# A change to a kernel

A Trainium2 kernel in raw Bass. Each change is traced through the code before it is run; then its result is given, and at the end why.

## The inputs

From the reference program:

~~~python
D_MODEL = 1024
BATCH = 1
SEQ = 256
DEPTH = 1
DEC_BATCH = 8
DEC_SEQ = 1
PAST_LEN = 256
PAGE_SIZE = 128
N_HEADS = 16
N_KV_HEADS = 8
HEAD_DIM = 64
ATT_WIDTH = N_HEADS * HEAD_DIM
KV_WIDTH = N_KV_HEADS * HEAD_DIM
Q_BLOCK = 128
FORGET_BIAS_INIT = 3.0
SSM_EXPAND = 2
D_INNER = SSM_EXPAND * D_MODEL
SSM_HEAD_DIM = 64
SSM_HEADS = D_INNER // SSM_HEAD_DIM
SSM_GROUPS = 4
D_STATE = 128
CONV_WIDTH = 4
CONV_DIM = D_INNER + 2 * SSM_GROUPS * D_STATE
SSD_CHUNK = 128
N_EXPERTS = 16
N_EXPERT_GROUPS = 4
EXPERTS_PER_GROUP = N_EXPERTS // N_EXPERT_GROUPS
TOP_K = 2
D_FF_EXPERT = D_MODEL // 2
IN_SIZES = (ATT_WIDTH, KV_WIDTH, KV_WIDTH, N_HEADS, D_INNER, CONV_DIM, SSM_HEADS, D_MODEL, D_MODEL)
IN_DIM = ATT_WIDTH + 2 * KV_WIDTH + N_HEADS + D_INNER + CONV_DIM + SSM_HEADS + 2 * D_MODEL
EPS = 1e-6
kernel_name = 'fox_ssd_gated_moe_adaln_decode_step'
~~~

The reference program's inputs, by name, type and shape:

~~~text
x_prompt: float32 [1, 256, 1024]
x_sample: float32 [8, 1, 1024]
cache_k: float32 [1, 20, 128, 8, 64]
cache_v: float32 [1, 20, 128, 8, 64]
cache_logf: float32 [1, 20, 128, 16]
state_ssm: float32 [1, 8, 32, 64, 128]
state_conv: float32 [1, 8, 3, 3072]
page_table: int32 [8, 2]
c_prompt: float32 [1, 1024]
c_sample: float32 [8, 1024]
w_mod: float32 [1, 1024, 6144]
b_mod: float32 [1, 6144]
g_norm1: float32 [1, 1024]
g_norm2: float32 [1, 1024]
w_in: float32 [1, 1024, 9264]
b_f: float32 [1, 16]
g_q: float32 [1, 64]
g_k: float32 [1, 64]
conv_w: float32 [1, 4, 3072]
conv_b: float32 [1, 3072]
dt_bias: float32 [1, 32]
a_log: float32 [1, 32]
d_skip: float32 [1, 32]
g_ssm: float32 [1, 2048]
w_pa: float32 [1, 1024, 1024]
w_pb: float32 [1, 2048, 1024]
w_o: float32 [1, 1024, 1024]
w_router: float32 [1024, 16]
b_router: float32 [16]
w_gate: float32 [1, 16, 1024, 512]
w_up: float32 [1, 16, 1024, 512]
w_down: float32 [1, 16, 512, 1024]
~~~

## The kernel

This version passes the check below. Parts that the changes do not touch are left out, as marked.

~~~python
import concourse.bass as bass
from concourse import mybir
from contextlib import ExitStack
F32 = mybir.dt.float32
BF16 = mybir.dt.bfloat16
I32 = mybir.dt.int32
ALU = mybir.AluOpType
ACT = mybir.ActivationFunctionType
AX = mybir.AxisListType
D = 1024
NP, NS = 256, 8
T = NP + NS
NC = NS + 1
KD = D // 128
NH, NKV, HD = 16, 8, 64
PAGE, NPG = 128, 2
KVW = NKV * HD
DI, SH, SG, NST = 2048, 32, 4, 128
CD = DI + 2 * SG * NST
NCB = CD // 128
NXB = DI // 128
HB = SH + NH
NE, EPG, NG, FF = 16, 4, 4, 512
EPS = 1e-6
COL_K, COL_V, COL_F = D, D + KVW, D + 2 * KVW
COL_Z = COL_F + NH
COL_X = COL_Z + DI
COL_DT = COL_X + CD
COL_G = COL_DT + SH
IN_DIM = COL_G + 2 * D
TOK = [(0, 128), (128, 128), (256, NS)]
SW = 256
SLOT = KD * SW
NSLOT = 6
NBANK = 7
BLK = 64
XW = 3 + NP + 4 * NS
XO = XW - 3
def build(nc, t):
    ctx = ExitStack()
    with ctx:
        def sb(name, shape, dt=F32):
            return ctx.enter_context(nc.sbuf_tensor(name, shape, dt))
        def sem(name):
            return ctx.enter_context(nc.semaphore(name))
        ring = sb("weight_ring", [128, NSLOT * SLOT])
        xT = sb("x_residual", [128, KD, T])
        hT = sb("h_normed", [128, KD, T])
        modT = sb("modulation", [128, 6 * KD, NC])
        gsc = sb("norm_gain", [128, KD, NC])
        ident = sb("identity", [128, 128])
        nident = sb("neg_identity", [HB, HB])
        ntri = sb("neg_triangle", [128, 3 * 128 + 1])
        cmask = sb("causal_mask", [128, 384])
        triu = sb("upper_triangle", [128, 128])
        onesf = sb("ones", [128, 128])
        blk = sb("head_blocks", [128, 128])
        striu = sb("strict_upper", [128, 128], BF16)
        onesb = sb("ones_bf", [128, 128], BF16)
        bm8 = sb("sample_rows", [NS, 128])
        bm2 = sb("sample_cols", [128, NS])
        iota = sb("slot_numbers", [128, BLK])
        w16 = sb("first_weights", [128, NE])
        thr = sb("round_limits", [1, 4])
        epsc = sb("eps_col", [128, 1])
        vec = sb("vectors", [128, 200])
        gqk = sb("qk_gain", [128, 2])
        hcol = sb("head_cols", [HB, 4])
        brow = sb("router_bias", [1, NE])
        cT = sb("cond_T", [128, KD, 32])
        wfd = sb("w_forget_dt", [128, KD, HB])
        wr = sb("w_router_sb", [128, KD, NE])
        pgs = sb("pages", [1, NS * NPG], I32)
        rs = sb("rstd", [128, 4, T])
        attT = sb("att_T", [128, KD, T])
        u = sb("conv_out", [128, NCB, T])
        cw = sb("conv_work", [128, 2 * XW + 2 * XO])
        xa = cw[:, 0:2 * XW].rearrange("p (s k) -> p s k", s=2)
        cacc = cw[:, 2 * XW:2 * XW + 2 * XO].rearrange("p (s k) -> p s k", s=2)
        tails = sb("conv_tails", [128, NCB, 27])
        yq = sb("y_T", [128, 4228])
        yT = yq[:, 0:NXB * T].rearrange("p (c t) -> p c t", c=NXB)
        fd = sb("dt_logf", [HB, T])
        acsT = sb("cums", [HB, NP])
        ex = sb("expand_in", [SH, 2 * NS + 1])
        tokc = sb("token_cols", [128, 7 * 32])
        lft = sb("logf_tok", [128, 3, NH])
        exo = sb("expanded", [128, NXB, 2 * NS + 1])
        sm2 = sb("small", [128, 64])
        fdw_all = sb("head_work", [128, 3, T])
        fdw = fdw_all[0:HB]
        tokrow = fdw_all[:, 0, :]
        mrow = sb("mod_rows", [128, SW])
        stT = sb("conv_states", [128, NCB, 24])
        zsS = sb("z_samples", [128, NXB, NS])
        ARENA = 14848
        ar = sb("arena", [128, ARENA])
        at = [0]
        def part(n):
            o = at[0]
            at[0] += n
            assert at[0] <= ARENA, at[0]
            return ar[:, o:o + n]
# ... lines 104 to 125 left out
        at[0] = 0
# ... lines 127 to 137 left out
        at[0] = 16 * T
# ... lines 139 to 159 left out
        def rows3(o, n=NE):
            return mr[:, o:o + 3 * n].rearrange("p (a e) -> p a e", a=3)
# ... lines 162 to 178 left out
        banks = [ctx.enter_context(nc.psum_tensor(f"bank{i}", [128, 512], F32)) for i in range(8)]
        sbank = banks[7]
        jobs = [("cT",), ("vecs",)] + [("xt", a, f) for a in range(3) for f in range(2)]
# ... lines 182 to 192 left out
        jobs += [("sp",), ("so", 0), ("sx", 0)] + [("z", i) for i in range(4)] + [("so", 1), ("sx", 1)]
        jobs += [("bs", 0), ("bs", 1), ("exp",)]
        jobs += [("bt", a) for a in range(2)]
        fill = {(0, 1): [("z", 4)], (0, 2): [("z", 5)], (0, 3): [("z", 6), ("ct", 0)], (0, 4): [("z", 7), ("ct", 1)],
                (0, 5): [("z", 8), ("ct", 2)], (0, 6): [("z", 9), ("ct", 3)], (0, 7): [("z", 10)], (1, 0): [("z", 11)],
                (1, 1): [("z", 12)], (1, 2): [("ct", 4)], (1, 3): [("z", 13)], (1, 4): [("z", 14)], (1, 5): [("ct", 5)],
                (1, 6): [("z", 15)]}
        for a in range(2):
            jobs += [("xs", a, g) for g in range(4)]
            if a == 1:
                jobs += [("s1", g) for g in range(4)]
            jobs += [("cb", a)]
            for b in range(8):
                jobs += [("ab", a, b)] + fill.get((a, b), [])
                if b >= 2:
                    jobs += [("y", a, b - 2)]
            jobs += [("y", a, 6), ("y", a, 7)]
        jobs += [("fs", i) for i in range(4)]
        merge = [("g", i) for i in range(16)] + [("pa", i) for i in range(8)]
        for g in range(SG):
            merge.insert(1 + 3 * g, ("yp", g))
        for i, j in enumerate(merge):
            if i % 3 == 2 and i // 3 < NS:
                jobs += [("ssm", i // 3)]
            jobs += [j]
        jobs += [("sw",), ("shr", 0), ("shr", 1), ("yn",)]
        jobs += [("pb", i) for i in range(8)]
        for i in range(8):
# ... lines 221 to 227 left out
        NOBANK = {"ss", "ssm", "sc", "lg"}
        bank_of, at_bank = {}, [0] * NBANK
        for n, j in enumerate([j for j in jobs + late if j[0] not in NOBANK]):
            b = n % NBANK if j not in late else (2, 3, 4, 0, 1, 5)[late.index(j)]
            at_bank[b] += 1
            bank_of[j] = (b, at_bank[b])
# ... lines 234 to 239 left out
        def slots_of(j):
            k = j[0]
            if k == "mod":
                return [("mod", 4 * j[1] + i) for i in range(4)]
            if k in ("q", "k", "v", "xbc", "z", "g"):
                base = {"q": 0, "k": COL_K, "v": COL_V, "xbc": COL_X, "z": COL_Z, "g": COL_G}[k]
                return [("in", base + SW * (j[1] // 2))]
            if k in ("pa", "o"):
                return [(k, j[1] // 2)]
            if k == "pb":
                return [(k, j[1] // 2, 0), (k, j[1] // 2, 1)]
            return []
# ... lines 252 to 259 left out
        slot_at, slot_count, arrived_at, held_by, before = {}, [0] * NSLOT, {}, {}, {}
# ... lines 261 to 282 left out
        def slot(s):
            r = slot_at[s]
            home = ring[:, r * SLOT:(r + 1) * SLOT] if r < NSLOT else \
                (attT[:].rearrange("p c t -> p (c t)")[:, 0:SLOT] if r == NSLOT else
                 u[:, 12:24, :].rearrange("p c t -> p (c t)")[:, 0:SLOT])
            return home.rearrange("p (k n) -> p k n", k=KD)
# ... lines 289 to 358 left out
        asg_ready = sem("assignment_ready")
        d21_ready = sem("top_two_difference_ready")
        rk_exp = sem("router_exp_ready")
        rk_ready = sem("ranks_ready")
        rk_shift = sem("ranks_shifted")
        sel_ready = sem("selection_ready")
        b7_filled = sem("token_id_bank_filled")
        b7_read = sem("token_id_bank_read")
        past_ready = sem("empty_places_marked")
        idx_ready = sem("token_rows_ready")
        xr_full = sem("token_rows_landed")
        selT_ready = sem("selection_T_ready")
        gate_done = sem("gate_product_done")
        up_done = sem("up_product_done")
        silu_ready = sem("gate_silu_ready")
        act_ready = sem("expert_act_ready")
        actT_done = sem("expert_act_transposed")
        actT_ready = sem("expert_act_T_copied")
        down_done = sem("down_product_done")
        out_ready = sem("expert_out_copied")
        comb_filled = sem("combined_bank_filled")
        comb_read = sem("combined_bank_read")
        xf_filled = sem("token_row_banks_filled")
        xf_read = sem("token_row_banks_read")
        samp_gated = sem("combined_samples_gated")
# ... lines 384 to 393 left out
        def stepper(eng, own):
            n = {}
            def link(ins, s=own):
                n[s.name] = n.get(s.name, 0) + 1
                ins.then_inc(s, 1)
                eng.wait_ge(s, n[s.name])
            return link
        def filled(eng, j):
            b, n = bank_of[j]
            eng.wait_ge(bank_filled[b], n)
            return banks[b]
        def release(eng, ins, j):
            b, n = bank_of[j]
            ins.then_inc(bank_read[b], 1)
            eng.wait_ge(bank_read[b], n)
        def read_out(eng, j):
            b, n = bank_of[j]
            eng.wait_ge(bank_read[b], n)
# ... lines 412 to 428 left out
        NPAIR = NE // 2
        NMS = len(mslot)
# ... lines 431 to 434 left out
        def load_no(j, kind, e):
            return 2 * turns.index((j, kind)) + e
        def moe_uses(s):
            return len(range(s, 6 * NPAIR, NMS))
        def comb_bank(c):
            return banks[(0, 1, 5, 6)[c % 4]]
        block = ctx.enter_context(nc.Block())
        @block.sync
        def _(sp):
            def load_small():
                sp.dma_start(wfd[:, :, 0:SH], win[:, :, COL_DT:COL_DT + SH]).then_inc(late_in, 16)
                sp.dma_start(wfd[:, :, SH:HB], win[:, :, COL_F:COL_F + NH]).then_inc(late_in, 16)
                sp.dma_start(wr[:], t["w_router"].rearrange("(k p) e -> p k e", p=128)).then_inc(late_in, 16)
                for h in range(2):
                    sp.dma_start(gqk[64 * h:64 * h + 64, 0:1], t["g_q"].rearrange("o d -> d o")).then_inc(late_in, 16)
                    sp.dma_start(gqk[64 * h:64 * h + 64, 1:2], t["g_k"].rearrange("o d -> d o")).then_inc(late_in, 16)
                sp.dma_start(hcol[0:SH, 0:1], t["dt_bias"].rearrange("o d -> d o")).then_inc(late_in, 16)
                sp.dma_start(hcol[SH:HB, 0:1], t["b_f"].rearrange("o d -> d o")).then_inc(late_in, 16)
                sp.dma_start(hcol[0:SH, 1:2], t["a_log"].rearrange("o d -> d o")).then_inc(late_in, 16)
                sp.dma_start(hcol[0:SH, 2:3], t["d_skip"].rearrange("o d -> d o")).then_inc(late_in, 16)
                sp.dma_start(brow[:], t["b_router"].rearrange("(o d) -> o d", o=1)).then_inc(late_in, 16)
            stored = 0
            def store_states(n):
                nonlocal stored
                while stored < n:
                    sp.wait_ge(st_new, 2 * stored + 2)
                    sp.dma_start(so_d[stored], sst[stored % 2].rearrange("p (c n) -> p c n", c=NXB))\
                      .then_inc(st_out[stored % 2], 16)
                    stored += 1
            def load_expert(n):
                (j, kind), e, s = turns[n // 2], n % 2, n % NMS
                sp.dma_start(mslot[s], (wg, wu, wdn)[kind][2 * j + e]).then_inc(moe_full[s], 16)
            def freed(n, r=0):
                j, kind = turns[n // 2]
                sp.wait_ge((gate_done, up_done, down_done)[kind],
                           (r * NPAIR + (j + 1)) * 2 if kind == 2 else r * NPAIR + (j + 1))
# ... lines 471 to 508 left out
            def filled_by(job):
                bk, use = bank_of[job]
                sp.wait_ge(bank_filled[bk], use)
# ... lines 512 to 544 left out
        def _(pool):
# ... lines 546 to 587 left out
            def page(i):
                return pool.value_load(pgs[0:1, bass.ds(i, 1)], min_val=0, max_val=ck.shape[0] - 1)
            with pool.Fori(0, NS) as b:
                for q in range(NPG):
                    pool.dma_start(lfc[:, q, bass.ds(b * NH, NH)], clf[page(b * NPG + q)]).then_inc(lf_in, 16)
            bk, use = bank_of[("xt", 2, 1)]
            pool.wait_ge(bank_filled[bk], use)
# ... lines 595 to 619 left out
            def load_state(b):
                if b >= 2:
                    pool.wait_ge(st_prod, b - 1)
                pool.dma_start(bc[b % 2], bc_d[b:b + 1, :].to_broadcast([128, 2 * SG * NST]))\
                    .then_inc(bc_full[b % 2], 16)
                if b >= 2:
                    pool.wait_ge(st_out[b % 2], 16 * (b // 2))
                pool.dma_start(sst[b % 2].rearrange("p (c n) -> p c n", c=NXB), st_d[b]).then_inc(st_full[b % 2], 16)
# ... lines 628 to 650 left out
            def high_rows(a):
                n = TOK[a][1]
                return h2tok[a][0:n].rearrange("t (k q) -> t q k", k=KD)
# ... lines 654 to 674 left out
        def _(act):
# ... lines 676 to 692 left out
            def shifted():
                act.wait_ge(h_samples, 1)
                for c in range(KD):
                    act.wait_ge(hs_ready, c + 1)
                    fn(hT[:, c, 0:NP], u[:, c, 0:NP], ACT.Identity, bias=modT[:, c, NS:NC]).then_inc(h_ready, 1)
            def conv_silu(i):
                act.wait_ge(conv_ready, i + 1)
                link(fn(u[:, i, 0:NP], cacc[:, i % 2, 0:NP], ACT.Silu))
                link(fn(u[:, i, NP:T], cacc[:, i % 2, NP + 3:XO:4], ACT.Silu), u_ready)
            for j in jobs:
                k = j[0]
                if k == "sp":
                    conv_silu(NCB - 1)
                    act.wait_ge(ss_max, 1)
                    link(fn(ps_s, sbank[:, 0:257], ACT.Exp, bias=sm2[:, 8:9], accum_out=sm2[:, 9:10]), ss_exp)
                ps = filled(act, j) if k in ("mod", "ssq", "q", "k", "qn", "kn", "v", "kt", "vt", "pt", "o2", "xbc",
                                             "sk", "sp", "so", "ct", "bs", "bt", "s1", "fs", "z", "g", "yp", "yn",
                                             "shr") or k == "hx" and j[2] == 0 else None
                if k == "mod":
                    release(act, fn(mrow[:], ps[:, 0:SW], ACT.Copy), j)
                elif k == "ssq":
                    act.wait_ge(consts, 3)
                    release(act, fn(rs[:, 0, :], ps[:, 0:T], ACT.Sqrt, bias=epsc[:], scale=1.0 / D), j)
                elif k == "fd":
                    shifted()
                    read_out(act, j)
                    link(fn(fdw[:, 0, :], fd[:], ACT.Abs))
                    link(fn(hcol[0:SH, 1:2], hcol[0:SH, 1:2], ACT.Exp))
                    link(fn(fdw[:, 0, :], fdw[:, 0, :], ACT.Exp, scale=-1.0), fd_exp)
                    act.wait_ge(fd_sp, 1)
                    for c in range(2):
                        cols = slice(128 * c, 128 * c + 128)
                        link(fn(fdw[0:SH, 1, cols], acsT[0:SH, cols], ACT.Exp,
                                bias=acsT[0:SH, 128 * c + 127:128 * c + 128], scale=-1.0))
                    link(fn(fdw[0:SH, 2, 0:128], fdw[0:SH, 2, 0:128], ACT.Exp))
                    link(fn(ex[:, NS:2 * NS], ex[:, NS:2 * NS], ACT.Exp), fd_e)
                elif k == "ft":
                    read_out(act, j)
                    act.dma_start(t["logf_prompt"].rearrange("o b (a p) h -> p (o b a) h", p=128),
                                  lft[:, 0:2, :]).then_inc(o_small, 16)
                    act.dma_start(t["logf_sample"].rearrange("o b q h -> (o b q) h"), lft[0:NS, 2, :])\
                       .then_inc(o_small, 16)
                elif k in ("q", "k"):
                    release(act, fn(qkT[:, j[1] + (8 if k == "k" else 0), :], ps[:, 0:T], ACT.Copy), j)
                elif k in ("qn", "kn"):
                    if k == "qn":
# ... lines 739 to 742 left out
                elif k in ("kt", "vt"):
                    a, (t0, n) = j[1], TOK[j[1]]
                    o, kind = (ktok[0:n, :], "k") if k == "kt" else (vtok[0:n, a, :], "v")
                    if k == "kt" and a:
                        act.wait_ge(o_k, 16 * a)
                    release(act, fn(o, ps[0:n, :], ACT.Copy), j)
                    dst = t[f"{kind}_prompt" if a < 2 else f"{kind}_sample"].rearrange("o b q h d -> (o b q) (h d)")
                    act.dma_start(dst[t0:t0 + n, :] if a < 2 else dst, o).then_inc(o_k if k == "kt" else o_small, 16)
                elif k == "s":
                    p = j[2]
# ... lines 753 to 835 left out
                elif k == "yn":
                    release(act, fn(sm2[:, 32:64], ps[:, 0:32], ACT.Sqrt, bias=epsc[:], scale=SG / DI), j)
                    act.wait_ge(sh_st, 16)
                    act.dma_start(shb[:, 0, :], sh_d[NS:NC, :].to_broadcast([128, D])).then_inc(shb_in, 16)
                    act.dma_start(shb[0:NS, 1, :], sh_d[0:NS, :]).then_inc(shb_in, 16)
                elif k == "shr":
# ... lines 842 to 874 left out
            def gathered(it, h):
                act.wait_ge(xf_filled, it * 2 + (h + 2))
                fn(xg[:, 4 * h:4 * h + 4, :], banks[5 + h][:].rearrange("p (k s) -> p k s", k=4), ACT.Copy)\
                    .then_inc(xf_read, 1)
            def put_out(it):
                for q in range(2):
                    act.wait_ge(down_done, it * 2 + (q + 1))
                    act.wait_ge(comb_filled, it * 8 + 1)
                    fn(outs[:, 512 * q:512 * q + 512], banks[2 + q][:], ACT.Copy).then_inc(out_ready, 1)
            def samples_of(it):
                act.wait_ge(samp_added, it + 1)
                for c in range(KD):
                    act.wait_ge(comb_read, it * 8 + (c + 9))
                    fn(ysb[:, c, :], comb_bank(c)[:, NP:T], ACT.Copy).then_inc(samp_read, 1)
            def pair(r, j):
                it = r * NPAIR + j
                act.wait_ge(gate_done, it + 1)
# ... lines 892 to 918 left out
        def _(dve):
# ... lines 920 to 923 left out
            def square(c):
                v.tensor_tensor(u[:, c, :], xT[:, c, :], xT[:, c, :], ALU.mult).then_inc(sq_ready, 1)
            def gain(o, gv):
                return v.scalar_tensor_tensor(gsc[:], modT[:, o:o + KD, :], 1.0,
                                              vec[:, gv:gv + KD].unsqueeze(2).to_broadcast([128, KD, NC]),
                                              ALU.add, ALU.mult)
            def normed():
                link(gain(8, 48))
                for c in range(KD):
                    v.scalar_tensor_tensor(u[:, c, 0:NP], xT[:, c, 0:NP], gsc[:, c, NS:NC], rs[:, 0, 0:NP],
                                           ALU.mult, ALU.mult).then_inc(hs_ready, 1)
                hs = hT[:, :, NP:T]
                link(v.tensor_tensor(hs, xT[:, :, NP:T], gsc[:, :, 0:NS], ALU.mult))
                link(v.tensor_tensor(hs, hs, rs[:, 0:1, NP:T].to_broadcast([128, KD, NS]), ALU.mult))
            def weigh(a, b):
                dve.wait_ge(seg_exp, 8 * a + b + 1)
                w3 = wd[:, b % 3, :].rearrange("p (h k) -> p h k", h=4)
                link(v.tensor_tensor(w3, w3, cbm[:, b // 2:b // 2 + 1, :].to_broadcast([128, 4, 128]), ALU.mult), w_ready)
            def state_sum(b):
                dve.wait_ge(st_prod, b + 1)
                link(v.tensor_reduce(yT[:, :, NP + b], prod.rearrange("p (c n) -> p c n", c=NXB), AX.X, ALU.add), st_red)
            def first_max(src, m, best):
                link(v.tensor_reduce(m, src, AX.X, ALU.max))
                link(v.tensor_tensor(eq, src, m.unsqueeze(2).to_broadcast([128, 3, NE]), ALU.is_equal))
                link(v.tensor_tensor(eq, eq, w16[:].unsqueeze(1).to_broadcast([128, 3, NE]), ALU.mult))
                link(v.tensor_reduce(rw[3], eq, AX.X, ALU.max))
                link(v.tensor_tensor(best, eq, rw[3].unsqueeze(2).to_broadcast([128, 3, NE]), ALU.is_equal))
# ... lines 951 to 963 left out
            for j in jobs:
# ... lines 965 to 987 left out
                elif k == "xt":
                    ps, a, f, (t0, n) = filled(dve, j), j[1], j[2], TOK[j[1]]
                    release(dve, v.tensor_copy(xT[:, 4 * f:4 * f + 4, t0:t0 + n],
                                               ps[:, 0:4 * n].rearrange("p (q t) -> p q t", q=4)), j)
                    if a == 2 and f == 1:
                        for c in range(KD):
                            square(c)
                elif k == "ssq":
                    read_out(dve, j)
                    dve.wait_ge(sq_ready, KD)
                    link(v.reciprocal(rs[:, 0, :], rs[:, 0, :]))
                elif k == "cst":
                    ps = filled(dve, j)
                    release(dve, v.tensor_copy(stT[:, 12 * j[1]:12 * j[1] + 12, :],
                                               ps[:, 0:288].rearrange("p (c s) -> p c s", c=12)), j)
                elif k == "fd":
                    ps = filled(dve, j)
                    dve.wait_ge(late_in, 16 * 12)
                    w0, w1, w2 = fdw[:, 0, :], fdw[:, 1, :], fdw[:, 2, :]
                    release(dve, v.tensor_scalar(fd[:], ps[0:HB, 0:T], hcol[:, 0:1], None, ALU.add), j)
                    link(v.tensor_scalar(gqk[:, 0:1], gqk[:, 0:1], HD ** -0.5, None, ALU.mult))
                    link(v.tensor_scalar(nident[:], ident[0:HB, 0:HB], -1.0, None, ALU.mult))
                    dve.wait_ge(fd_exp, 1)
                    link(v.tensor_scalar(w1, w0, 2.0, None, ALU.add))
                    link(v.reciprocal(w1, w1))
                    link(v.tensor_tensor(w0, w0, w1, ALU.mult))
                    link(v.tensor_tensor(w1, w0, w0, ALU.mult))
                    link(v.tensor_scalar(w2, w1, 1.0 / 15, None, ALU.mult))
                    for c in (13, 11, 9, 7, 5, 3):
                        link(v.scalar_tensor_tensor(w2, w2, 1.0 / c, w1, ALU.add, ALU.mult))
                    link(v.scalar_tensor_tensor(w2, w2, 1.0, w0, ALU.add, ALU.mult))
                    link(v.tensor_scalar(w1[0:SH], fd[0:SH, :], 0.0, None, ALU.max))
                    link(v.scalar_tensor_tensor(fd[0:SH, :], w2[0:SH], 2.0, w1[0:SH], ALU.mult, ALU.add))
                    link(v.tensor_scalar(w1[SH:HB], fd[SH:HB, :], 0.0, None, ALU.min))
                    link(v.scalar_tensor_tensor(fd[SH:HB, :], w2[SH:HB], -2.0, w1[SH:HB], ALU.mult, ALU.add))
                    link(v.tensor_scalar(hcol[0:SH, 1:2], hcol[0:SH, 1:2], -1.0, None, ALU.mult))
                    link(v.tensor_scalar(w0[0:SH], fd[0:SH, :], hcol[0:SH, 1:2], None, ALU.mult))
                    for c in range(2):
                        cols = slice(128 * c, 128 * c + 128)
                        link(v.tensor_tensor_scan(acsT[0:SH, cols], onesf[0:SH, :], w0[0:SH, cols], 0.0,
                                                  ALU.mult, ALU.add))
                        link(v.tensor_tensor_scan(acsT[SH:HB, cols], onesf[SH:HB, :], fd[SH:HB, cols],
                                                  acsT[SH:HB, 127:128] if c else 0.0, ALU.mult, ALU.add))
                    link(v.tensor_scalar(w2[0:SH, 0:128], onesf[0:SH, :], acsT[0:SH, 255:256], None, ALU.mult))
                    link(v.tensor_copy(ex[:, 0:NS], fd[0:SH, NP:T]))
                    link(v.tensor_copy(ex[:, 2 * NS:2 * NS + 1], hcol[0:SH, 2:3]))
# ... lines 1034 to 1103 left out
                elif k == "sx":
                    ps, hf = filled(dve, j), j[1]
                    for m in range(4):
                        for h in range(2):
# ... lines 1108 to 1112 left out
                elif k == "exp":
                    ps = filled(dve, j)
                    release(dve, v.tensor_copy(exo[:], ps[:, 0:NXB * 17].rearrange("p (c k) -> p c k", c=NXB)), j)
                    link(v.tensor_tensor(exo[:, :, 0:NS], exo[:, :, 0:NS], u[:, 0:NXB, NP:T], ALU.mult), xds_ready)
                elif k == "xs":
                    ps, a, g = filled(dve, j), j[1], j[2]
                    dve.wait_ge(o_small, 16 * 5)
                    dt = tokc[:, 32 * a + 8 * g:32 * a + 8 * g + 8].unsqueeze(2).to_broadcast([128, 8, HD])
                    release(dve, v.tensor_tensor(xd[:, a, 512 * g:512 * g + 512].rearrange("p (h d) -> p h d", h=8),
                                                 ps.rearrange("p (h d) -> p h d", h=8), dt, ALU.mult), j)
                elif k == "cb":
                    ps = filled(dve, j)
                    release(dve, v.tensor_tensor(cbm, ps.rearrange("p (g k) -> p g k", g=SG),
                                                 triu[:].unsqueeze(1).to_broadcast([128, SG, 128]), ALU.mult), j)
                elif k == "ab":
                    ps, a, b = filled(dve, j), j[1], j[2]
                    if a == 0 and b == 0:
                        dve.wait_ge(bs_out, 16)
                    for i in range(4):
                        h = 4 * b + i
                        if i == 0 and a == 1:
                            dve.wait_ge(et_ready, b + 1)
                        ins = v.tensor_scalar(wd[:, b % 3, 128 * i:128 * i + 128], ps[:, 128 * i:128 * i + 128],
                                              tokc[:, 64 + 32 * a + h:65 + 32 * a + h], 0.0, ALU.subtract, ALU.min)
                    release(dve, ins, j)
                    if b:
                        weigh(a, b - 1)
                elif k == "y":
                    a, b = j[1], j[2]
                    if b == 6:
                        weigh(a, 7)
                    ps = filled(dve, j)
                    for q in range(2):
                        hp, tk = 2 * b + q, slice(128 * a, 128 * a + 128)
                        ins = v.scalar_tensor_tensor(yT[:, hp, tk], u[:, hp, tk], exo[:, hp, 16:17],
                                                     ps[:, 128 * q:128 * q + 128], ALU.mult, ALU.add)
                    release(dve, ins, j)
                    if a == 1:
                        read_out(dve, ("z", 2 * b))
                        read_out(dve, ("z", 2 * b + 1))
                        hp = slice(2 * b, 2 * b + 2)
                        link(v.tensor_tensor(yT[:, hp, 0:NP], yT[:, hp, 0:NP], zb[:, hp, :], ALU.mult), zg_done)
                        link(v.tensor_tensor(u[:, hp, 0:NP], yT[:, hp, 0:NP], yT[:, hp, 0:NP], ALU.mult))
# ... lines 1156 to 1252 left out
            def select(r, j):
                for a, (t0, n) in enumerate(TOK):
                    ins = v.tensor_tensor(sel[0:n, a, :].rearrange("p (e s) -> p e s", e=2),
                                          iota[0:n].unsqueeze(1).to_broadcast([n, 2, BLK]),
                                          rk1[0:n, a, 2 * j:2 * j + 2].unsqueeze(2).to_broadcast([n, 2, BLK]),
                                          ALU.is_equal)
                ins.then_inc(sel_ready, 1)
            def tokens_of(r, j):
                dve.wait_ge(b7_filled, r * NPAIR + (j + 2))
                v.tensor_scalar(past, sbank[:, 0:1], 0.5, 4096.0, ALU.is_lt, ALU.mult).then_inc(past_ready, 1)
                dve.wait_ge(past_ready, r * NPAIR + (j + 1))
                v.scalar_tensor_tensor(idx[:, j:j + 1], sbank[:, 0:1], -1.0, past, ALU.add, ALU.add).then_inc(idx_ready, 1)
                v.tensor_copy(idf[:, j:j + 1], sbank[:, 0:1])
                v.tensor_copy(wsl[0:64, j:j + 1], sbank[0:64, 1 + 2 * j:2 + 2 * j])
                v.tensor_copy(wsl[64:128, j:j + 1], sbank[64:128, 2 + 2 * j:3 + 2 * j]).then_inc(b7_read, 1)
            def multiply(it):
                dve.wait_ge(silu_ready, it + 1)
                dve.wait_ge(up_done, it + 1)
                v.tensor_tensor(hact.rearrange("s (k p) -> s p k", k=4), gact.rearrange("s (p k) -> s p k", k=4),
                                banks[1][:].rearrange("s (p k) -> s p k", k=4), ALU.mult).then_inc(act_ready, 1)
            def combined(it):
                for c in range(KD):
                    dve.wait_ge(comb_filled, it * 8 + (c + 2))
                    v.scalar_tensor_tensor(xT[:, c, 0:NP], comb_bank(c)[:, 0:NP], modT[:, 40 + c, NS:NC], xT[:, c, 0:NP],
                                           ALU.mult, ALU.add).then_inc(comb_read, 1)
                dve.wait_ge(samp_read, it * 8 + 9)
                v.tensor_tensor(ygs, ysb, modT[:, 40:48, 0:NS], ALU.mult).then_inc(samp_gated, 1)
                dve.wait_ge(samp_gated, it + 1)
                v.tensor_tensor(xT[:, :, NP:T], xT[:, :, NP:T], ygs, ALU.add).then_inc(samp_added, 1)
# ... lines 1282 to 1284 left out
            with dve.Fori(0, rounds) as r:
# ... lines 1286 to 1301 left out
                combined(r * NPAIR + (NPAIR - 1))
                v.tensor_scalar(rk1, rk1, -float(BLK), None, ALU.add).then_inc(rk_shift, 1)
        @block.tensor
        def _(pe):
# ... lines 1306 to 1309 left out
            def start(j):
                b, n = bank_of[j]
                if n > 1:
                    pe.wait_ge(bank_read[b], n - 1)
                return banks[b]
            def done(ins, j):
                ins.then_inc(bank_filled[bank_of[j][0]], 1)
            def landed(s):
                pe.wait_ge(slot_full[slot_at[s]], arrived_at[s])
            def flip(out, x):
                k = x.shape[0]
                return tr(out, x, ident[0:k, 0:k])
            for j in jobs:
                k = j[0]
                ps = start(j) if j in bank_of and (k != "s" or j[2] == 0) else None
                if k == "cT":
                    pe.wait_ge(consts, 1)
                    pe.wait_ge(cond_ready, 1)
                    for c in range(KD):
                        ins = flip(ps[:, NC * c:NC * c + NC], crow[0:NC, 128 * c:128 * c + 128])
                elif k == "vecs":
                    pe.wait_ge(small_in, 16 * 6)
                    flip(ps[:, 0:104], vrow[0:104, 0, :])
                    ins = flip(ps[:, 104:200], vrow[0:96, 1, :])
                elif k == "mod":
                    read_out(pe, ("cT",))
                    for i in range(4):
# ... lines 1337 to 1374 left out
                elif k in ("q", "k", "v", "xbc", "z", "g"):
                    s, h = slots_of(j)[0], j[1] % 2
                    landed(s)
                    for c in range(KD):
                        if k == "q":
                            for x in range(2):
                                o = HD * (2 * x + h)
                                ins = mm(ps[64 * x:64 * x + 64, 0:T], slot(s)[:, c, o:o + HD], hT[:, c, :],
                                         start=c == 0, stop=c == KD - 1, tile_position=(0, 64 * x))
                            continue
                        w = slot(s)[:, c, 128 * h:128 * h + 128]
                        ins = mm(ps[:, 0:T], w, hT[:, c, :], start=c == 0, stop=c == KD - 1)
                elif k in ("kn", "qn"):
                    pe.wait_ge(qk_sq, 1 if k == "kn" else 2 + j[1] // 4)
                    ins = mm(ps[:, 0:T], blk[:], u[:, j[1] % 4, :], start=True, stop=True)
                elif k == "kt":
                    t0, n = TOK[j[1]]
                    pe.wait_ge(qk_ready, 1)
                    for m in range(4):
                        ins = flip(ps[0:n, 128 * m:128 * m + 128], qkT[:, 8 + m, t0:t0 + n])
                elif k == "vt":
                    t0, n = TOK[j[1]]
                    read_out(pe, ("v", 3))
                    for m in range(4):
                        ins = flip(ps[0:n, 128 * m:128 * m + 128], vT[:, m, t0:t0 + n])
                elif k == "s":
                    if j[2] == 1:
                        continue
                    c = j[1]
                    m, s = c // 2, c % 2
                    pair = [ps, start(("s", c, 1))]
                    pe.wait_ge(qk_ready, 3)
                    pe.wait_ge(fd_e, 1)
                    for q0, lo, n in ((0, 0, 128), (128, 128, 256)):
                        for p in range(2):
                            r = slice(64 * p, 64 * p + 64)
                            mm(pair[p][:, lo:lo + n], qkT[r, c, q0:q0 + 128], qkT[r, 8 + m, 0:n], start=True, stop=False)
                        for p in range(2):
                            h = 4 * m + 2 * p + s
                            neg = nident[SH:HB, SH + h:SH + h + 1].to_broadcast([NH, 128])
                            ins = mm(pair[p][:, lo:lo + n], neg, acsT[SH:HB, 0:n], start=False, stop=True)
                            if lo:
                                done(ins, ("s", c, p))
                    continue
                elif k == "pt":
                    p = j[2]
                    pe.wait_ge(p_ready, 2 * j[1] + p + 1)
                    for q in range(3):
                        ins = flip(ps[:, 128 * q:128 * q + 128], pb[:, p, 128 * q:128 * q + 128])
                elif k == "o2":
                    c = j[1]
                    for p in range(2):
                        read_out(pe, ("pt", c, p))
                    for lo, a, q, first, last in ((0, 0, 0, True, True), (128, 0, 128, True, False), (128, 1, 256, False, True)):
                        for p in range(2):
                            g = 2 * (c // 2) + p
                            ins = mm(ps[64 * p:64 * p + 64, lo:lo + 128], vtok[:, a, 64 * g:64 * g + 64],
                                     pT[:, p, q:q + 128], start=first, stop=last, tile_position=(0, 64 * p))
                elif k == "sk":
# ... lines 1434 to 1483 left out
                elif k == "exp":
                    for c in range(NXB):
                        for h in range(2):
                            w = ident[0:SH, 2 * c + h:2 * c + h + 1].to_broadcast([SH, 64])
                            ins = mm(ps[64 * h:64 * h + 64, 17 * c:17 * c + 17], w, ex[:], start=True, stop=True)
                elif k == "bt":
                    for q in range(4):
# ... lines 1491 to 1495 left out
                elif k == "s1":
                    g = j[1]
                    read_out(pe, ("bt", 0))
                    pe.wait_ge(xe_ready, 1)
                    ins = mm(ps[:], btok[:, 0, 128 * g:128 * g + 128], xe[:, 0, 512 * g:512 * g + 512],
                             start=True, stop=True)
                elif k == "cb":
                    tk = slice(128 * j[1], 128 * j[1] + 128)
                    for g in range(SG):
                        ins = mm(ps[:, 128 * g:128 * g + 128], u[:, NXB + g, tk], u[:, NXB + SG + g, tk],
                                 start=True, stop=True)
                elif k == "ab":
                    a, b = j[1], j[2]
                    for i in range(4):
                        h = 4 * b + i
                        ins = mm(ps[:, 128 * i:128 * i + 128], ident[0:SH, h:h + 1].to_broadcast([SH, 128]),
                                 acsT[0:SH, 128 * a:128 * a + 128], start=True, stop=True)
                elif k == "y":
                    a, b = j[1], j[2]
                    pe.wait_ge(w_ready, 8 * a + b + 1)
                    read_out(pe, ("xs", a, b // 2))
                    if a == 1:
                        pe.wait_ge(ce_ready, b + 1)
                        read_out(pe, ("s1", 3))
                    for i in range(4):
                        h = 4 * b + i
                        o = ps[64 * (i % 2):64 * (i % 2) + 64, 128 * (i // 2):128 * (i // 2) + 128]
                        ins = mm(o, xd[:, a, 64 * h:64 * h + 64], wd[:, b % 3, 128 * i:128 * i + 128],
                                 start=True, stop=a == 0)
                        if a == 1:
                            ins = mm(o, s1T[:, 64 * h:64 * h + 64], ce[:, b % 3, 128 * i:128 * i + 128],
                                     start=False, stop=True)
                elif k == "fs":
                    i = j[1]
# ... lines 1530 to 1613 left out
            def ids(r, j):
                pe.wait_ge(sel_ready, r * NPAIR + (j + 1))
                pe.wait_ge(b7_read, r * NPAIR + (j + 1))
                for a, (t0, n) in enumerate(TOK):
                    ins = mm(sbank[:, 0:1 + NE], sel[0:n, a, :], tokw[0:n, a, :], start=a == 0, stop=a == 2)
                ins.then_inc(b7_filled, 1)
# ... lines 1620 to 1632 left out
            def weights(r, j, kind, e):
                n = load_no(j, kind, e)
                s, use = n % NMS, n // NMS + 1
                pe.wait_ge(moe_full[s], (r * moe_uses(s) + use) * 16)
                return mslot[s].rearrange("p (k n) -> p k n", k=(KD, KD, 4)[kind])
# ... lines 1638 to 1651 left out
            def turn_act(it):
                pe.wait_ge(act_ready, it + 2)
                for q in range(4):
                    ins = flip(banks[4][:, 128 * q:128 * q + 128], hact[:, 128 * q:128 * q + 128])
                ins.then_inc(actT_done, 1)
            def down(r, j):
                it = r * NPAIR + j
                pe.wait_ge(actT_ready, it + 1)
                pe.wait_ge(out_ready, it * 2 + 1)
                ws = [weights(r, j, 2, e) for e in range(2)]
                for q in range(2):
                    for c in range(4):
                        for e in range(2):
                            ins = mm(banks[2 + q][BLK * e:BLK * e + BLK, :], aT[:, c, BLK * e:BLK * e + BLK],
                                     ws[e][:, c, 512 * q:512 * q + 512], start=c == 0,
                                     stop=c == 3, tile_position=(0, BLK * e))
                    ins.then_inc(down_done, 1)
            def combine(r, j):
                it = r * NPAIR + j
                pe.wait_ge(selT_ready, it + 1)
                if j + 2 < NPAIR:
                    pe.wait_ge(xf_read, it * 2 + 8)
                for c in range(KD):
                    if c % 4 == 0:
                        pe.wait_ge(out_ready, it * 2 + (c // 4 + 2))
                    if c >= 4:
                        pe.wait_ge(samp_read, it * 8 + (c - 2))
                    mm(comb_bank(c)[:, 0:T], outs[:, 128 * c:128 * c + 128], selT[:, j % 2, :], start=True, stop=True)\
                        .then_inc(comb_filled, 1)
# ... lines 1681 to 1714 left out
OUTS = [("y_prompt", (1, NP, D)), ("y_sample", (NS, 1, D)), ("k_prompt", (1, 1, NP, NKV, HD)),
# ... lines 1716 to 1718 left out
def kernel(**inputs):
# ... lines 1720 to 1724 left out
    for name, x in inputs.items():
        a = np.ascontiguousarray(x)
        arrays["in_" + name] = a
        t[name] = nc.dram_tensor("in_" + name, a.shape, mybir.dt.from_np(a.dtype), kind="ExternalInput").ap()
    for name, shape in OUTS:
        t[name] = nc.dram_tensor("out_" + name, shape, F32, kind="ExternalOutput").ap()
    t["h2_scratch"] = nc.dram_tensor("h2_scratch", (T, D), F32, kind="Internal").ap()
    t["sh_scratch"] = nc.dram_tensor("sh_scratch", (NC, D), F32, kind="Internal").ap()
    t["bc_scratch"] = nc.dram_tensor("bc_scratch", (NS, 2 * SG * NST), F32, kind="Internal").ap()
# ... lines 1734 to 1737 left out
~~~

## The check

Each version is built for the chip and then run in the instruction-level simulator with its race detector on. The run must end, and the outputs must be finite and agree with the reference within bounds. A version can fail by a data race, a semaphore race, a deadlock, NaN or inf, wrong values, a read of memory that it has not written, or a refusal by the build. The simulator fills memory that was never written with NaN and refuses most reads of bytes that still belong to an earlier tile.

## Change 1, to the kernel above

~~~diff
--- before.py
+++ after.py
@@ -49,7 +49,7 @@
         modT = sb("modulation", [128, 6 * KD, NC])
         gsc = sb("norm_gain", [128, KD, NC])
         ident = sb("identity", [128, 128])
-        nident = sb("neg_identity", [HB, HB])
+        nident = sb("neg_identity", [64 + HB, HB])
         ntri = sb("neg_triangle", [128, 3 * 128 + 1])
         cmask = sb("causal_mask", [128, 384])
         triu = sb("upper_triangle", [128, 128])
@@ -81,7 +81,7 @@
         yq = sb("y_T", [128, 4228])
         yT = yq[:, 0:NXB * T].rearrange("p (c t) -> p c t", c=NXB)
         fd = sb("dt_logf", [HB, T])
-        acsT = sb("cums", [HB, NP])
+        acsT = sb("cums", [64 + HB, NP])
         ex = sb("expand_in", [SH, 2 * NS + 1])
         tokc = sb("token_cols", [128, 7 * 32])
         lft = sb("logf_tok", [128, 3, NH])
@@ -368,6 +368,7 @@
         idx_ready = sem("token_rows_ready")
         xr_full = sem("token_rows_landed")
         selT_ready = sem("selection_T_ready")
+        acs_copied = sem("cums_copied_to_upper_rows")
         gate_done = sem("gate_product_done")
         up_done = sem("up_product_done")
         silu_ready = sem("gate_silu_ready")
@@ -720,6 +721,7 @@
                     link(fn(hcol[0:SH, 1:2], hcol[0:SH, 1:2], ACT.Exp))
                     link(fn(fdw[:, 0, :], fdw[:, 0, :], ACT.Exp, scale=-1.0), fd_exp)
                     act.wait_ge(fd_sp, 1)
+                    act.dma_start(acsT[64:64 + HB, :], acsT[0:HB, :]).then_inc(acs_copied, 16)
                     for c in range(2):
                         cols = slice(128 * c, 128 * c + 128)
                         link(fn(fdw[0:SH, 1, cols], acsT[0:SH, cols], ACT.Exp,
@@ -1006,7 +1008,8 @@
                     w0, w1, w2 = fdw[:, 0, :], fdw[:, 1, :], fdw[:, 2, :]
                     release(dve, v.tensor_scalar(fd[:], ps[0:HB, 0:T], hcol[:, 0:1], None, ALU.add), j)
                     link(v.tensor_scalar(gqk[:, 0:1], gqk[:, 0:1], HD ** -0.5, None, ALU.mult))
-                    link(v.tensor_scalar(nident[:], ident[0:HB, 0:HB], -1.0, None, ALU.mult))
+                    for r in (0, 64):
+                        link(v.tensor_scalar(nident[r:r + HB, :], ident[r:r + HB, r:r + HB], -1.0, None, ALU.mult))
                     dve.wait_ge(fd_exp, 1)
                     link(v.tensor_scalar(w1, w0, 2.0, None, ALU.add))
                     link(v.reciprocal(w1, w1))
@@ -1403,6 +1406,7 @@
                     c = j[1]
                     m, s = c // 2, c % 2
                     pair = [ps, start(("s", c, 1))]
+                    pe.wait_ge(acs_copied, 16)
                     pe.wait_ge(qk_ready, 3)
                     pe.wait_ge(fd_e, 1)
                     for q0, lo, n in ((0, 0, 128), (128, 128, 256)):
@@ -1411,8 +1415,9 @@
                             mm(pair[p][:, lo:lo + n], qkT[r, c, q0:q0 + 128], qkT[r, 8 + m, 0:n], start=True, stop=False)
                         for p in range(2):
                             h = 4 * m + 2 * p + s
-                            neg = nident[SH:HB, SH + h:SH + h + 1].to_broadcast([NH, 128])
-                            ins = mm(pair[p][:, lo:lo + n], neg, acsT[SH:HB, 0:n], start=False, stop=True)
+                            hr = slice(64 * p + SH, 64 * p + HB)
+                            neg = nident[hr, SH + h:SH + h + 1].to_broadcast([NH, 128])
+                            ins = mm(pair[p][:, lo:lo + n], neg, acsT[hr, 0:n], start=False, stop=True)
                             if lo:
                                 done(ins, ("s", c, p))
                     continue
@@ -1507,9 +1512,9 @@
                 elif k == "ab":
                     a, b = j[1], j[2]
                     for i in range(4):
-                        h = 4 * b + i
-                        ins = mm(ps[:, 128 * i:128 * i + 128], ident[0:SH, h:h + 1].to_broadcast([SH, 128]),
-                                 acsT[0:SH, 128 * a:128 * a + 128], start=True, stop=True)
+                        h, r = 4 * b + i, 64 * (i % 2)
+                        ins = mm(ps[:, 128 * i:128 * i + 128], ident[r:r + SH, r + h:r + h + 1].to_broadcast([SH, 128]),
+                                 acsT[r:r + SH, 128 * a:128 * a + 128], start=True, stop=True)
                 elif k == "y":
                     a, b = j[1], j[2]
                     pe.wait_ge(w_ready, 8 * a + b + 1)
~~~

### Trace

1. The hunks, in order.
- `nident` grows from [48, 48] to [112, 48] (HB = 32 + 16 = 48).
- `acsT` grows from [48, 256] to [112, 256].
- New semaphore `acs_copied`.
- ACT, job "fd": a new SBUF to SBUF DMA `acsT[64:112, :] <- acsT[0:48, :]`, +16 on `acs_copied`, after `act.wait_ge(fd_sp, 1)`.
- DVE, job "fd": `nident` is written in two ops, rows 0:48 and rows 64:112.
- PE, job "s": new `pe.wait_ge(acs_copied, 16)`.
- PE, job "s": the second matmul reads `nident` and `acsT` at `hr`, rows 32:48 for p = 0 and 96:112 for p = 1.
- PE, job "ab": `ident` and `acsT` are read at rows r:r+32 with r = 0, 64, 0, 64 for i = 0..3, all into the one bank `ps`.

2. Space. Bytes per partition stay 192 for `nident` and 1024 for `acsT`; only the partition count rises, to 112, under 128. SBUF use is unchanged. One more semaphore is added; the full list is partly left out, so the total cannot be formed.

3. The copy DMA. Is its source complete when issued? DVE writes `acsT[0:32]` and `acsT[32:48]` in four scans over columns 0:128 and 128:256, each under `link`, which makes DVE wait for completion. The increment of `fd_sp` is left out. The printed ACT lines directly after `act.wait_ge(fd_sp, 1)` read `acsT[0:SH, cols]` for both halves. They also exponentiate `fdw[0:SH, 2, 0:128]` and `ex[:, NS:2 * NS]`; the first is written by `v.tensor_scalar(w2[0:SH, 0:128], ...)`, which DVE issues after all four linked scans. So `fd_sp` must stand after the scans, and rows 0:48 × 256 columns are all written. It is a plain fp32 copy issued from ACT with increment 16, legal on that queue. Source 0:48 and destination 64:112 do not overlap. The ACT Exp ops that follow only read `acsT[0:32]`.

4. Who else touches `acsT[64:112]`? The printed readers are PE in "s" and "ab". `acs_copied` has one incrementer and one value, 16, so `wait_ge(acs_copied, 16)` can be met only by the whole DMA. The "s" job waits directly. "ab" has no wait of its own. The "s" jobs are not among the printed job lines, and they cannot be in the later left-out part: `("pa", i)` in `merge` consumes the attention result. They therefore stand in lines 182 to 192, ahead of "ab", and the PE sequencer has passed the wait before it issues any "ab" matmul. No cycle arises: the DMA depends on `fd_sp` only, as `fd_e` already does, and PE waits on `fd_e` at the same place.

5. `nident`. For r = 0: `nident[0:48, :] = -ident[0:48, 0:48]`. For r = 64: `nident[64:112, :] = -ident[64:112, 64:112]`, shape [48, 48], input and output both starting at partition 64. So `nident[64 + k, k] = -1`. Rows 48:64 are never written and no printed line reads them. Both ops are linked and precede the scans, hence `fd_sp`, hence the DMA and `acs_copied`; PE is ordered behind them through that chain.

6. Values in "s". c = 0: m = 0, s = 0; p = 0 gives h = 0, `hr` = 32:48, column 32; p = 1 gives h = 2, `hr` = 96:112, column 34, with -1 at row 64 + 34 = 98, which pairs with `acsT[98]` = copy of `acsT[34]`. c = 7: m = 3, s = 1, p = 1 gives h = 15, column 47, row 111 = copy of row 47. c = 3, p = 1: h = 7, column 39, row 103. The products equal the old ones. Both operands start at partition 96; the Trainium skill, "TensorE: Matmul & The Clock Gate", lists 0/32/64/96 as tile row positions taken from the operands' start. How `mm` derives the position is left out.

7. Banks in "s". Does the new row tile 96 share a bank with another row tile? `pair[0]` and `pair[1]` are separate jobs, in different banks. Before, bank `pair[1]` took rows 64:128 then rows 32:48, two disjoint row ranges; now it takes rows 64:128 then 96:112, which overlap. Bank `pair[0]` keeps 0:64 then 32:48. The two K = 16 matmuls at rows 32 and 96 go to different banks. Within one "s" job this hunk adds no pair of disjoint row tiles on one bank.

8. Values in "ab". a = 0, b = 0: i = 0, h = 0, r = 0; i = 1, h = 1, r = 64, `ident[64:96, 65:66]` has its 1 at row 65, selecting `acsT[65]` = copy of row 1. b = 3, i = 3: h = 15, column 79. a = 1, b = 7, i = 3: h = 31, `ident[64:96, 95:96]`, columns 128:256 of `acsT[64:96]`. All in range and equal to the old selection. Each matmul has `start=True, stop=True` on its own 128 columns; the clearing of written-bits leaves earlier data in place and nothing accumulates.

9. Banks in "ab". Do two row tiles write one bank unordered? `ps = start(j)` is one bank for all four matmuls: `ps[:, 128 * i:128 * i + 128]`, 128 partitions, so all four quadrants, columns 0:128, 128:256, 256:384, 384:512. Before, all four had K = 32 at rows 0:32, one row tile. Now i = 0 and 2 run on row tile 0 and i = 1 and 3 on row tile 64, same K = 32, M = 128 tiling. The loop body holds only `ins = mm(...)`: no `then_inc`, no `wait_ge` between the four; `done` applies to the last `ins` only. The TensorE page states that matmuls in distinct row groups run concurrently, starting about 4 ns apart, and that start and end follow program order, which still lets their writes overlap in time. The Trainium skill, "PSUM — Partial Sum Buffer", states that different row tiles may not access one bank at the same time, that software must synchronise them, and that two TensorE writes from different row tiles of one tiling mode into one bank × quadrant raise the collision error at four or more fp32 columns; disjoint columns do not help. Here each writes 128 columns. Matmul i = 0 (tile 0) and i = 1 (tile 64) of ("ab", 0, 0) collide, and so do the pairs 1–2 and 2–3, in all 16 "ab" jobs.

10. Weighing. The DMA, its semaphore, the `nident` rows and the selected values all close (steps 3 to 8). The one fault found is in step 9, and it is present on every schedule, since nothing in the PE stream separates the matmuls. A build refusal of the start at partition 96 would come earlier but no printed line or rule points to it. The run should stop at ("ab", 0, 0) with a PSUM bank conflict between row tiles 0 and 64.

Verdict before the run: it fails with a data race (chance of passing: 22 in 100).

### Result

The version failed with a data race.

~~~text
PsumBankConflict: PSUM bank conflict (core 0): PE WRITE(bank4) and the earlier PE WRITE(bank4) both use PSUM bank 4, partitions 0-31, and nothing orders them: the earlier instruction is PE instruction #1101 and engine PE is only synchronized with PE instructions through #1076. PSUM collision: two Tensor Engine matmuls from different row tiles (stationary operands at SBUF partitions 0 and 64, tiling mode 32x128) write the same PSUM bank quadrant (partitions 0-127 and 0-127) without ordering. The PE array runs different row tiles of one tiling mode concurrently; on trn2 this is NRT error 1004 (PSUM_COLLISION) at 4 or more fp32 columns per matmul and silently wrong sums at 1-2 columns.
Prior Instruction I-6797 :  PE Matmult wait:S[bank_read4]>=22 out=[dt.float32@bank4_set:[[512, 128], [1, 128]]] in=[dt.float32@cums_set:[[256, 32], [1, 128]], dt.float32@identity_set:[[128, 32], [0, 128]]] start_tensor_calc=True stop_tensor_calc=True tile_size=(32, 128) tile_position=(0, 0) 
Current Instruction I-6798 :  PE Matmult out=[dt.float32@bank4_set+128:[[512, 128], [1, 128]]] in=[dt.float32@cums_set+16384:[[256, 32], [1, 128]], dt.float32@identity_set+8257:[[128, 32], [0, 128]]] start_tensor_calc=True stop_tensor_calc=True tile_size=(32, 128) tile_position=(64, 0) 
~~~

## Trying a fix

Step 9 found this fault. I-6797 is i = 0 (position (0, 0), `bank4_set`), and I-6798 is i = 1 (position (64, 0), `bank4_set+128`). Each job needs one row tile for its bank, so `b` rather than `i` must pick `r`; no wait is needed.

~~~diff
--- before.py
+++ after.py
@@ -1513,5 +1513,5 @@
                     a, b = j[1], j[2]
                     for i in range(4):
-                        h, r = 4 * b + i, 64 * (i % 2)
+                        h, r = 4 * b + i, 64 * (b % 2)
                         ins = mm(ps[:, 128 * i:128 * i + 128], ident[r:r + SH, r + h:r + h + 1].to_broadcast([SH, 128]),
                                  acsT[r:r + SH, 128 * a:128 * a + 128], start=True, stop=True)
~~~

All four matmuls of an "ab" job now share row tile 0 or 64, and successive jobs take alternate tiles in different banks. Reuse of a bank waits in `start(j)` for `bank_read`. The largest column stays 64 + 31 = 95, and the copied rows are still read. The remaining risk is a later access in left-out lines, such as a rewrite of `acsT` rows; no printed line shows one. Chance of passing: 89 in 100.

The patched version passed the check.

The run confirms that one row tile per "ab" job cures the fault; the patched version was not run on a chip. "must" is false: a semaphore between tiles would also serve. "alternate tiles in different banks" fails once: 13 bank jobs stand between ("ab", 0, 7) and ("ab", 1, 0), which puts them 14 places apart over seven banks, so they share a bank, ordered by `bank_read`. Overlap of two tiles within a job is given up; only ("ab", 0, 0) and ("ab", 0, 1) stand adjacent.

## Why change 1 failed

The rule stands in the Trainium skill, "PSUM — Partial Sum Buffer": different row tiles of one tiling mode must not write one bank and quadrant unsynchronised, even at disjoint columns. Each matmul here writes 128 columns, so a chip should raise the collision error too (not run). Before the change, all four matmuls of a job read rows `0:SH`, a single row tile, so queue order was enough.

The trace in hindsight. Step 9 decided it, and the failing run confirms its first pair, in ("ab", 0, 0). Its pairs 1–2 and 2–3 and the other 15 jobs are not shown by that run, which stopped at the first. Steps 3 and 5 (the increment of `fd_sp`), step 4 (the place of the "s" jobs) and step 9's remark on `done` rested on left-out lines. The patched version keeps the copy DMA, `nident` and the "s" hunks unchanged, which settles, for the build and the simulator, the doubt of steps 6 and 10 about a start at partition 96. The trace named no second fault, and the run showed none.

To carry over. When a change moves matmul operands to another start partition to use a second row tile, list for each PSUM bank the row tiles that write it. Two row tiles of one tiling mode that write the same quadrant need separate banks, or a wait or an explicit drain between them, even when their output columns are disjoint.
